# A change to a kernel

A Trainium2 kernel in Tile for eight cores. Each change is traced through the code before it is run; then its result is given, and at the end why.

## The inputs

From the reference program:

~~~python
D_MODEL = 1024
BATCH = 1
SEQ = 512
DEPTH = 2
GRID_W = 64
CTX_LEN = 256
EPS = 1e-6
NA_HEADS = 8
NA_HEAD_DIM = 64
NA_WIDTH = NA_HEADS * NA_HEAD_DIM
NA_KH = 8
NA_KW = 16
HG_HEADS = 4
HG_KEY_DIM = 128
HG_VAL_DIM = 128
HG_KEY = HG_HEADS * HG_KEY_DIM
HG_VAL = HG_HEADS * HG_VAL_DIM
HG_CHUNK = 32
D_FF = 2816
CONV_W = 3
N_EVEN = (DEPTH + 1) // 2
N_ODD = DEPTH // 2
EV_SIZES = [NA_WIDTH, NA_WIDTH, NA_WIDTH, HG_KEY, HG_KEY, HG_KEY, HG_VAL, HG_VAL]
EV_IN = sum(EV_SIZES)
EV_SPLITS = [int(s) for s in np.cumsum(EV_SIZES)[:-1]]
EV_MIX = NA_WIDTH + HG_VAL
kernel_name = "hybrid_na_hgrn2_shortconv_dit_block"
_drawn_inputs = setup_float32
def setup_float32(seed: int = 0) -> dict:
    key = jax.random.key(0)
    ks = jax.random.split(key, 24)
    f32 = jnp.float32
    nrm = lambda k, shape, s: jax.random.normal(k, shape, f32) * s
    D = D_MODEL
    return {
        "x": nrm(ks[0], (BATCH, SEQ, D), 1.0),
        "c": nrm(ks[1], (BATCH, D), 1.0),
        "ctx": nrm(ks[2], (BATCH, CTX_LEN, D), 1.0),
        "c_ctx": nrm(ks[3], (D,), 1.0),
        "ada_w": nrm(ks[4], (DEPTH, D, 6 * D), 0.5 * D ** -0.5),
        "ada_b": nrm(ks[5], (DEPTH, 6 * D), 0.02),
        "norm_mix_w": 1.0 + nrm(ks[6], (DEPTH, D), 0.02),
        "norm_ffn_w": 1.0 + nrm(ks[7], (DEPTH, D), 0.02),
        "ev_w_in": nrm(ks[8], (N_EVEN, D, EV_IN), D ** -0.5),
        "ev_w_out": nrm(ks[9], (N_EVEN, EV_MIX, D), EV_MIX ** -0.5),
        "na_rpb": nrm(ks[10], (N_EVEN, NA_HEADS, 2 * NA_KH - 1, 2 * NA_KW - 1), 0.1),
        "hg_lb_logits": nrm(ks[11], (N_EVEN + 1, 2, HG_KEY), 0.1),
        "hg_norm_w": 1.0 + nrm(ks[12], (N_EVEN, HG_VAL), 0.02),
        "od_w_in": nrm(ks[13], (N_ODD, D, 3 * D), D ** -0.5),
        "od_conv_w": nrm(ks[14], (N_ODD, CONV_W, D), CONV_W ** -0.5),
        "od_conv_b": nrm(ks[15], (N_ODD, D), 0.02),
        "od_w_out": nrm(ks[16], (N_ODD, D, D), D ** -0.5),
        "ffn_w_up": nrm(ks[17], (DEPTH, D, 2 * D_FF), D ** -0.5),
        "ffn_conv_w": nrm(ks[18], (DEPTH, CONV_W, D_FF), CONV_W ** -0.5),
        "ffn_conv_b": nrm(ks[19], (DEPTH, D_FF), 0.02),
        "ffn_w_down": nrm(ks[20], (DEPTH, D_FF, D), D_FF ** -0.5),
        "final_norm_w": 1.0 + nrm(ks[21], (D,), 0.02),
    }
def setup_float32(seed=0):
    import zlib
    import numpy as np
    out = dict(_drawn_inputs(seed))
    spreads = {}
    factors = {'ctx': 2.713,
     'norm_mix_w': 4.603,
     'norm_ffn_w': 5.914,
     'na_rpb': 8.0,
     'hg_lb_logits': 8.0,
     'hg_norm_w': 8.0,
     'od_conv_b': 64.0,
     'ffn_conv_b': 8.0,
     'final_norm_w': 7.726}
    for name, (base, spread) in spreads.items():
        noise = np.random.default_rng([zlib.crc32(name.encode()), seed]).standard_normal(out[name].shape)
        drawn = base * np.exp(spread * noise) if base else spread * noise
        out[name] = __import__('jax').numpy.asarray(drawn.astype(out[name].dtype))
    for name, factor in factors.items():
        out[name] = (out[name] * factor).astype(out[name].dtype)
    return out
def setup_inputs():
    return {k: jnp.asarray(v).astype(jnp.bfloat16) for k, v in setup_float32(0).items()}
~~~

## The kernel

This version passes the check below. Parts that the changes do not touch are left out, as marked.

~~~python
import numpy as np
import ml_dtypes
import concourse.bass as bass
from concourse import mybir
BF = mybir.dt.bfloat16
F32 = mybir.dt.float32
I16 = mybir.dt.int16
ACT = mybir.ActivationFunctionType
OP = mybir.AluOpType
AX = mybir.AxisListType
G = [list(range(8))]
EPS = 1e-6
def input_shard_spec():
    return {}
def _consts():
    i = np.arange(128)
    ident = np.eye(128)
    anti = ident[::-1]
    s, t = i[:, None], i[None, :]
    same = (s // 32) == (t // 32)
    ind = np.zeros((128, 4))
    ind[i, i // 32] = 1
# ... lines 23 to 31 left out
    for d in range(2):
        le = (s <= t) if d == 0 else (s >= t)
        lt = (s > t) if d == 0 else (s < t)
        inc = le & same
        suf = lt & same
        m01 = np.full((128, 128), 1.0 if d == 0 else 0.0)
        m10 = np.full((128, 128), 0.0 if d == 0 else 1.0)
        par.append(np.concatenate([inc, suf, lt, m01, m10], 1).astype(np.float64))
    return fixed.astype(ml_dtypes.bfloat16), np.stack(par).astype(ml_dtypes.bfloat16)
def kernel(tc, ins, outs):
    nc = tc.nc
    out = outs[0]
    fixed_np, par_np = _consts()
    fixed_d = nc.inline_tensor(fixed_np, name="cfixed")
    par_d = nc.inline_tensor(par_np, name="cpar")
    pid = nc.partition_id()
    par = pid % 2
    head = pid // 2
    e4 = par * 4
    from contextlib import ExitStack
    es = ExitStack()
    with es:
        P = es.enter_context(tc.sbuf_pool(name="sb", bufs=1))
        PS = es.enter_context(tc.psum_pool(name="ps", bufs=8))
        DR = es.enter_context(tc.tile_pool(name="dr", bufs=1, space=bass.MemoryType.DRAM))
        es.enter_context(tc.manual_schedule(engines={mybir.EngineType.PE, mybir.EngineType.SP, mybir.EngineType.DVE, mybir.EngineType.Activation}))
        epst = P.tile([128, 1], F32, name="epst")
        nc.vector.memset(epst[:], EPS)
        def rsqrt(dst, src, n):
            nc.scalar.activation(out=dst, in_=src, func=ACT.Ln, bias=epst[0:dst.shape[0]], scale=1.0 / n)
            nc.scalar.activation(out=dst, in_=dst, func=ACT.Exp, scale=-0.5)
        def after(later, earlier):
            tc.add_manual_dep(later.ins, earlier.ins.name,
                              mybir.DependencyInfo(mybir.DependencyClass.Sync, mybir.DependencyReason.DATA), reason="weight stream order")
        def bank(dt=F32):
            n = 512 if dt == F32 else 1024
            return PS.tile([128, n], dt, tag="b", name="bk")
        fz = P.tile([128, 512], BF, name="fz")
        nc.vector.memset(fz[:], 0.5)
        def keep_warm(n, rhs=None, lhs=None):
            b = bank()
            rhs = fz[:] if rhs is None else rhs
            lhs = fz[:, 0:128] if lhs is None else lhs
            for _ in range(n):
                nc.tensor.matmul(out=b[:, 0:rhs.shape[-1]], lhsT=lhs, rhs=rhs, start=True, stop=True)
        keep_warm(9)
        cin = P.tile([128, 2, 8], BF, name="cin")
        nc.scalar.dma_start(out=cin[:, 0], in_=ins["c"].rearrange("b (p k) -> (b p) k", k=8))
        nc.sync.dma_start(out=cin[:, 1], in_=ins["c_ctx"].rearrange("(p k) -> p k", k=8))
        def table(name, dep=None):
            t = nc.scalar.preload_act_table_set(name)
            if dep is not None:
                after(t, dep)
            return t
        SIG, LNX, GEL, EXT = "sigmoid_and_others", "natural_log_exp_and_others", "gelu_and_others", "exp_and_others"
        table(SIG)
        aw = [ins["ada_w"][l].rearrange("(p k) n -> p k n", k=8) for l in range(2)]
        cst = P.tile([128, 516], BF, name="cst")
        nc.sync.dma_start(out=cst[:], in_=fixed_d[:, :])
        ident, anti, ones = cst[:, 0:128], cst[:, 128:256], cst[:, 256:384]
        ind, cmask = cst[:, 384:388], cst[:, 388:516].rearrange("p (j c) -> p j c", j=4)
        xt = P.tile([128, 6, 1024], BF, name="xt", tag="W0")
        def load_x(i):
            nc.sync.dma_start(out=xt[:, i:i + 2], in_=(ins["ctx"][0] if i == 4 else ins["x"][0, 128 * i:128 * i + 256]).rearrange("(i p) n -> p i n", p=128))
        load_x(4)
        load_x(0)
        adaA = P.tile([128, 8, 256], BF, name="adaA", tag="adaA")
        nc.sync.dma_start(out=adaA[:], in_=aw[0][:, :, bass.ds(pid * 256, 256)])
        vr1 = P.tile([128, 128], BF, name="vr1")
        nc.sync.dma_start(out=vr1[0:96], in_=ins["ada_b"].rearrange("l (r p) -> (l r) p", p=128))
        load_x(2)
        nc.sync.dma_start(out=vr1[96:112], in_=ins["norm_mix_w"].rearrange("l (r p) -> (l r) p", p=128))
        nc.sync.dma_start(out=vr1[112:128], in_=ins["norm_ffn_w"].rearrange("l (r p) -> (l r) p", p=128))
        lbl = P.tile([128, 2, 128], BF, name="lbl")
        lbv = ins["hg_lb_logits"].rearrange("a d n -> a (d n)")
        for a in range(2):
            nc.sync.dma_start(out=lbl[:, a], in_=lbv[a, bass.ds(par * 512 + head * 128, 128)].partition_broadcast(128))
        vr2 = P.tile([16, 128], BF, name="vr2")
        cvr = P.tile([8, 352], BF, name="cvr")
        rp = P.tile([1, 512], BF, name="rp")
        nc.gpsimd.memset(rp[:], 0.0)
        scr = DR.tile([1, 512], BF, name="scr")
        rt = P.tile([128, 8, 48], BF, name="rt")
        cpar = P.tile([128, 640], BF, name="cpar")
        sg = P.tile([128, 2, 8], F32, name="sg")
        sgi = nc.scalar.activation(out=sg[:], in_=cin[:], func=ACT.Sigmoid)
        sc = P.tile([128, 8, 2, 2], BF, name="sc")
        scv = sc[:].rearrange("p k a h -> p a k h")
        nc.vector.tensor_tensor(out=sg[:], in0=sg[:], in1=cin[:], op=OP.mult)
        nc.vector.tensor_copy(out=scv[:, :, :, 0], in_=sg[:])
        nc.vector.tensor_tensor(out=scv[:, :, :, 1], in0=sg[:], in1=scv[:, :, :, 0], op=OP.subtract)
        def ag(dst, src, name):
            with tc.collective(replica_groups=G, shared_outs=[dst], sems=1) as cc:
                (s,) = cc.sems
                cc.remote_dma_broadcast_einops(dst, src, remote_sem=s, repeat="R p f -> S p R f")
                cc.wait_inc(s, 16, acquire=[dst])
        def a2a(dst, src):
            with tc.collective(replica_groups=G, shared_outs=[dst], sems=1) as cc:
                (s,) = cc.sems
                cc.remote_dma_broadcast_einops(dst, src, remote_sem=s, rearrange="R P S F -> S P R F")
                cc.wait_inc(s, 16, acquire=[dst])
        vT = P.tile([128, 2, 128], F32, name="vT")
        def vecs(i, vr, n):
            b = bank(BF)
            nc.tensor.transpose(out=b[:, 0:n], in_=vr[:], identity=ident[0:n, 0:n])
            nc.vector.tensor_copy(out=vT[:, i, 0:n], in_=b[:, 0:n])
        cv = P.tile([128, 3, 8], F32, name="cv")
        adab = vT[:, 0, 0:96]
        nmw = vT[:, 0, 96:112].rearrange("p (l m) -> p l m", l=2)
        nfw = vT[:, 0, 112:128].rearrange("p (l m) -> p l m", l=2)
        fnw, hnw = vT[:, 1, 0:8], vT[:, 1, 8:12]
        odc = vT[:, 1, 12:16]
        fcw = cv[:, :, 0:6].rearrange("p j (l t) -> p l j t", l=2)
        fcb = cv[:, :, 6:8].rearrange("p j l -> p l j")
        def vec(name, n=8):
            return P.tile([128, n], F32, name=name)
        ss = P.tile([128, 6], F32, name="ss")
        rs = P.tile([128, 6], F32, name="rs")
        junk = P.tile([128, 1024], BF, name="junk", tag="hg0")
        junk2 = P.tile([128, 1024], BF, name="junk2", tag="hg1")
        table(LNX, sgi)
        dg = P.tile([128, 6, 128], BF, name="dg")
        def squares(i):
            nc.scalar.activation(out=junk[:], in_=xt[:, i], func=ACT.Square, accum_out=ss[:, i:i + 1])
            nc.vector.scalar_tensor_tensor(out=junk2[:], in0=xt[:, i + 1], scalar=1.0, in1=xt[:, i + 1], op0=OP.mult, op1=OP.mult, accum_out=ss[:, i + 1:i + 2])
            rsqrt(rs[:, i:i + 2], ss[:, i:i + 2], 1024)
        def diags(i):
            for ii in (i, i + 1):
                nc.vector.tensor_scalar(out=dg[:, ii], in0=ident, scalar1=rs[:, ii:ii + 1], scalar2=None, op0=OP.mult)
        squares(4)
        squares(0)
        diags(4)
        diags(0)
        keep_warm(4)
        keep_warm(8, xt[:, 4, 0:512])
        b = bank()
        for i in range(2):
            for k in range(8):
                nc.tensor.matmul(out=b[:, 4 * i:4 * i + 4], lhsT=adaA[:, k, 128 * i:128 * i + 128], rhs=sc[:, k].rearrange("p a h -> p (a h)"), start=(k == 0), stop=(k == 7))
        ma = P.tile([128, 4], F32, name="ma")
        mai = nc.vector.tensor_reduce(out=ma[:], in_=b[:, 0:8].rearrange("p (a h) -> p a h", h=2), axis=AX.X, op=OP.add)
        MA = P.tile([128, 8, 4], F32, name="MA")
        ag(MA[:], ma[:], "MA")
        cb4 = [bank() for _ in range(4)]
        for m in range(8):
            for i in range(2):
                o = 256 * (m // 4) + 128 * i
                nc.tensor.matmul(out=cb4[m % 4][:, o:o + 128], lhsT=xt[:, 4 + i, 128 * m:128 * m + 128], rhs=dg[:, 4 + i], start=True, stop=True)
        squares(2)
        vecs(0, vr1, 128)
        wi = P.tile([128, 8, 640], BF, name="wi", tag="wi")
        wiv = ins["ev_w_in"][0].rearrange("(k p) n -> p k n", p=128)
        for dst, n, off in ((384, 128, head * 128 + par * 512 + 2048), (512, 128, head * 128 + 3072),
                            (256, 128, head * 128 + 1536), (0, 64, pid * 64), (64, 64, pid * 64 + 512),
# ... lines 186 to 196 left out
        hnwS = P.tile([128, 1], BF, name="hnwS")
# ... lines 198 to 201 left out
        adaB0 = P.tile([128, 8, 512], BF, name="adaB0", tag="adaB0")
# ... lines 203 to 206 left out
        adaB1 = P.tile([128, 8, 768], BF, name="adaB1", tag="T0")
        nc.sync.dma_start(out=adaB1[:], in_=aw[1][:, :, bass.ds(pid * 768, 768)])
        xo = P.tile([128, 512], BF, name="xo")
        nc.sync.dma_start(out=xo[:], in_=ins["x"][0, bass.ds(head * 128, 128), bass.ds(par * 512, 512)])
        wo = P.tile([128, 8, 512], BF, name="wo", tag="wo")
        nc.sync.dma_start(out=wo[:], in_=ins["ev_w_out"][0].rearrange("(k p) n -> p k n", p=128)[:, :, bass.ds(par * 512, 512)])
        wu, wd = [None, None], [[None] * 3, [None] * 3]
        def load_up(l, h, gate=None):
            if h == 0:
                wu[l] = P.tile([128, 8, 704], BF, name=f"wu{l}", tag=("U0" if l == 0 else "T0"))
            v = ins["ffn_w_up"][l].rearrange("(k p) n -> p k n", p=128)
            d = nc.sync.dma_start(out=wu[l][:, :, 352 * h:352 * h + 352], in_=v[:, :, bass.ds(pid * 352 + 2816 * h, 352)])
            if gate is not None:
                after(d, gate)
        def load_down(l, j, gate=None):
            v = ins["ffn_w_down"][l].rearrange("(r q) n -> q r n", q=352)
            n = (128, 128, 96)[j]
            t = P.tile([128, 8, 512], BF, name=f"wd{l}{j}", tag=(("W0", "W1", "wi"), ("W2", "wo", "wd12"))[l][j])
            d = nc.sync.dma_start(out=t[0:n], in_=v[128 * j:128 * j + n, :, bass.ds(par * 512, 512)])
            if gate is not None:
                after(d, gate)
            wd[l][j] = t
        def load_odin(g, gate=None):
            ov = ins["od_w_in"][0].rearrange("(k p) (g n) -> p k g n", p=128, g=3)
            d = nc.sync.dma_start(out=wod[:, :, 128 * g:128 * g + 128], in_=ov[:, :, g, bass.ds(pid * 128, 128)])
            if gate is not None:
                after(d, gate)
        def load_odout():
            w = P.tile([128, 8, 512], BF, name="woo", tag="adaB0")
            nc.sync.dma_start(out=w[:], in_=ins["od_w_out"][0].rearrange("(k p) n -> p k n", p=128)[:, :, bass.ds(par * 512, 512)])
            return w
        SA = P.tile([128, 2, 16], F32, name="SA")
        MAv = MA[:].rearrange("p r (i a) -> p a r i", i=2)
        A0 = P.tile([128, 2, 8], F32, name="A0")
# ... lines 241 to 245 left out
        hT = P.tile([128, 8, 768], BF, name="hT", tag="W2")
        def evac_h(on_act, dst, src, A, Sh, m):
            if on_act:
                return nc.scalar.activation(out=dst, in_=src, func=ACT.Identity, bias=Sh[:, m:m + 1], scale=A[:, m:m + 1])
            else:
                return nc.vector.tensor_scalar(out=dst, in0=src, scalar1=A[:, m:m + 1], scalar2=Sh[:, m:m + 1], op0=OP.mult, op1=OP.add)
        def evac_c(m):
            o = 256 * (m // 4)
            evac_h(m % 2 == 0, hT[:, m, 512:768], cb4[m % 4][:, o:o + 256], Ac, Sc, m)
        diags(2)
        bx, lev = [], []
        for m in (0, 4, 1, 5, 2, 6, 3, 7):
            evac_c(m)
        keep_warm(2)
        for m in range(8):
            bx.append(bank())
# ... lines 262 to 278 left out
        lb = P.tile([128, 2, 128], F32, name="lb")
        nc.vector.tensor_tensor(out=lb[:, 0], in0=lbl[:, 0], in1=lbl[:, 1], op=OP.subtract)
        lb2 = P.tile([128, 128], F32, name="lb2")
        nc.scalar.activation(out=lb2[:], in_=lb[:, 0], func=ACT.Sigmoid, scale=-1.0)
        lb1 = lb2[:].unsqueeze(1).to_broadcast([128, 6, 128])
        sgn = P.tile([128, 6, 128], F32, name="sgn", tag="wod")
        sgq = P.tile([128, 4, 128], F32, name="sgq", tag="gs")
        kk = P.tile([128, 6, 128], F32, name="kk", tag="tg")
        lf = P.tile([128, 6, 128], BF, name="lf")
        qs = P.tile([128, 4, 128], BF, name="qs")
        vv = P.tile([128, 6, 128], BF, name="vv")
        kb = P.tile([128, 6, 128], BF, name="kb")
# ... lines 291 to 300 left out
        with tc.issue_after(tl.ins):
            nc.scalar.activation(out=lf[:, 0:4], in_=kk[:, 0:4], func=ACT.Ln, scale=-1.0, bias=1.0)
            llf = nc.scalar.activation(out=lf[:, 4:6], in_=kk[:, 4:6], func=ACT.Ln, scale=-1.0, bias=1.0)
        nc.gpsimd.tensor_copy(out=kb[:], in_=kk[:])
        hnwF = P.tile([128, 1], F32, name="hnwF")
        nc.gpsimd.tensor_scalar(out=hnwF[64:128], in0=hnwS[64:128], scalar1=0.5, scalar2=None, op0=OP.mult)
        nc.vector.tensor_copy(out=vv[:, 0:4].rearrange("p i n -> p (i n)"), in_=vk[:])
        with tc.issue_after(lkk.ins):
            vecs(1, vr2, 16)
            b = bank(BF)
            for j, n in ((0, 128), (1, 128), (2, 96)):
                nc.tensor.transpose(out=b[0:n, 8 * j:8 * j + 8], in_=cvr[:, 128 * j:128 * j + n], identity=ident[0:8, 0:8])
            nc.gpsimd.memset(cv[96:128, 2], 0.0)
            nc.vector.tensor_copy(out=cv[:, 0:2].rearrange("p j a -> p (j a)"), in_=b[:, 0:16])
            nc.vector.tensor_copy(out=cv[0:96, 2], in_=b[0:96, 16:24])
        bias = P.tile([128, 4, 8, 32], BF, name="bias")
        for j, eo in enumerate((16, 8, 8, 0)):
            nc.gpsimd.tensor_tensor(out=bias[:, j], in0=rt[:, :, eo:eo + 32], in1=cmask[:, j].unsqueeze(1).to_broadcast([128, 8, 32]), op=OP.add)
        lfx = lf[:, 0:4].rearrange("p i n -> p (i n)")
        flat = lambda t: t.rearrange("p i n -> p (i n)")
        b2, bc, b1 = bank(), bank(), bank()
        nc.tensor.matmul(out=b2[:], lhsT=tsuf, rhs=lfx, start=True, stop=True)
# ... lines 323 to 330 left out
        def lat_qk(k0, k1):
            for k in range(k0, k1):
                nc.tensor.matmul(out=pa[:], lhsT=wi[:, k, 0:128], rhs=hT[:, k, 0:512], start=(k == 0), stop=(k == 7))
        lat_qk(0, 3)
        E1 = P.tile([128, 4, 128], BF, name="E1")
        E1n = P.tile([128, 4, 128], BF, name="E1n")
        E2 = P.tile([128, 6, 128], BF, name="E2")
        D = P.tile([128, 16], F32, name="D")
        qe = P.tile([128, 4, 128], BF, name="qe")
        ke = P.tile([128, 4, 128], BF, name="ke")
        kd = P.tile([128, 6, 128], BF, name="kd")
# ... lines 342 to 349 left out
        S = P.tile([128, 16, 128], BF, name="S", tag="adaA")
        U = P.tile([128, 16, 128], F32, name="U", tag="W0")
# ... lines 352 to 359 left out
        for i in range(2):
            nc.tensor.matmul(out=b[:, 0:128], lhsT=kd[:, 4 + i], rhs=vv[:, 4 + i], start=(i == 0), stop=(i == 1))
        u4 = lambda i: ubs[i][:].rearrange("p (t n) -> p t n", t=4)
        nc.scalar.copy(out=Uv[:, 0], in_=u4(0))
        nc.vector.tensor_copy(out=Uv[:, 1], in_=u4(1))
# ... lines 365 to 372 left out
        qT = P.tile([64, 4, 8, 16], BF, name="qT")
        kT = P.tile([64, 768], BF, name="kT")
        vTt = P.tile([64, 768], BF, name="vTt")
        sendO = P.tile([128, 4, 2, 128], BF, name="sendO", tag="sd1")
# ... lines 377 to 381 left out
        def chain(j):
            ca = par * (15 - 2 * j) + j
            cb = par * (15 - 2 * (j + 1)) + j + 1
            nc.vector.scalar_tensor_tensor(out=S[:, bass.ds(cb, 1)].rearrange("p a n -> p (a n)"),
                                           in0=S[:, bass.ds(ca, 1)].rearrange("p a n -> p (a n)"),
                                           scalar=D[:, bass.ds(ca, 1)],
                                           in1=U[:, bass.ds(ca, 1)].rearrange("p a n -> p (a n)"), op0=OP.mult, op1=OP.add)
# ... lines 389 to 392 left out
        qkT = P.tile([128, 1024], BF, name="qkT")
# ... lines 394 to 401 left out
        def logits(j):
            lg = bank()
            qj = qT[:, j].rearrange("p r c -> p (r c)")
            nc.tensor.matmul(out=lg[:, 0:256].rearrange("p (r c) -> p r c", r=8), lhsT=qj, rhs=kTr[:, :, W0[j]:W0[j] + 32], start=True, stop=False, skip_group_check=True)
            nc.tensor.matmul(out=lg[:, 256:512], lhsT=qj, rhs=kT[:, 512:768], start=False, stop=False, skip_group_check=True)
            nc.tensor.matmul(out=lg[:, 0:256], lhsT=anti, rhs=bias[:, j].rearrange("p r c -> p (r c)"), start=False, stop=True, skip_group_check=True)
            lgs.append(lg)
        prs, dgs, nms, sms = [], [], [], []
        def row_max(j):
            nms.append(P.tile([128, 1], F32, name=f"nm{j}"))
            nc.vector.tensor_reduce(out=nms[j][:], in_=lgs[j][:], axis=AX.X, op=OP.max, negate=True)
        def row_exp(j):
            sms.append(P.tile([128, 1], F32, name=f"sm{j}"))
            prs.append(P.tile([128, 512], BF, name=f"pr{j}"))
            nc.scalar.activation(out=prs[j][:], in_=lgs[j][:], func=ACT.Exp, bias=nms[j][:], accum_out=sms[j][:])
        def row_norm(j):
            nc.vector.reciprocal(out=sms[j][:], in_=sms[j][:])
            dgs.append(P.tile([128, 128], BF, name=f"dj{j}"))
            nc.vector.tensor_scalar(out=dgs[j][:], in0=ident, scalar1=sms[j][:], scalar2=None, op0=OP.mult)
        vw = P.tile([128, 10, 64], BF, name="vw")
        sendA = P.tile([64, 4, 2, 128], BF, name="sendA", tag="sd0")
        def apply_v(j):
            pt = bank()
            for i in range(4):
                nc.tensor.matmul(out=pt[:, 128 * i:128 * i + 128], lhsT=prs[j][:, 128 * i:128 * i + 128], rhs=dgs[j][:], start=True, stop=True)
            prT = P.tile([128, 512], BF, name=f"prT{j}", tag=f"prT{j}")
            nc.scalar.copy(out=prT[:], in_=pt[:, 0:512])
            return prT
        def apply_v2(j, prT):
            o = 128 * (j % 2)
            for i in range(4):
                vi = 2 * j + i if i < 2 else 6 + i
                nc.tensor.matmul(out=pao[j // 2][0:64, o:o + 128], lhsT=vw[:, vi], rhs=prT[:, 128 * i:128 * i + 128], start=(i == 0), stop=(i == 3))
        def send_a(j):
            nc.vector.tensor_copy(
                out=sendA[0:64, :, 0].rearrange("p g (r c) -> p g r c", r=2)[:, :, :, 16 * j:16 * j + 16],
                in_=pao[j // 2][0:64, 128 * (j % 2):128 * (j % 2) + 128].rearrange("p (g r c) -> p g r c", g=4, r=2))
# ... lines 439 to 448 left out
        th = P.tile([128, 512], F32, name="th", tag="gs")
        nc.scalar.activation(out=th[64:128], in_=pb[64:128], func=ACT.Tanh, scale=0.5)
        vcp = P.tile([64, 8, 128], BF, name="vcp")
        for j in range(4):
            nc.gpsimd.tensor_copy(out=vcp[:, 2 * j:2 * j + 2].rearrange("p a (r c) -> p (a r) c", r=4), in_=vTr[:, :, W0[j]:W0[j] + 32])
        for j in range(4):
            row_norm(j)
            chain(7 + j)
        att = P.tile([128, 4, 128], BF, name="att")
        nc.gpsimd.memset(att[:], 0.0)
        b = bank()
        for i in range(4):
# ... lines 461 to 463 left out
        gx = P.tile([128, 512], F32, name="gx", tag="fg")
# ... lines 465 to 467 left out
        def ada2(i0, i1):
            for i in range(i0, i1):
                w = adaB0[:, :, 128 * i:128 * i + 128] if i < 4 else adaB1[:, :, 128 * i - 512:128 * i - 384]
                for k in range(8):
                    nc.tensor.matmul(out=ab[:, 2 * i:2 * i + 2], lhsT=w[:, k], rhs=sc[:, k, 0], start=(k == 0), stop=(k == 7))
# ... lines 473 to 483 left out
        mb = P.tile([128, 10], F32, name="mb")
        mbi = nc.vector.tensor_reduce(out=mb[:], in_=ab[:, 0:20].rearrange("p (a h) -> p a h", h=2), axis=AX.X, op=OP.add)
        nc.vector.scalar_tensor_tensor(out=gx[64:128], in0=th[64:128], scalar=1.0, in1=pb[64:128], op0=OP.add, op1=OP.mult)
        sendG = P.tile([128, 4, 2, 128], BF, name="sendG", tag="sd2")
# ... lines 488 to 508 left out
        wod = P.tile([128, 8, 384], BF, name="wod", tag="wod")
# ... lines 510 to 514 left out
        x1 = P.tile([128, 4, 128], F32, name="x1", tag="xr", bufs=2)
        b = bank(BF)
        for m in range(4):
            nc.tensor.transpose(out=b[:, 128 * m:128 * m + 128], in_=xo[:, 128 * m:128 * m + 128], identity=ident)
        nc.scalar.copy(out=x1[:].rearrange("p m t -> p (m t)"), in_=b[:, 0:512])
        MB = P.tile([128, 8, 10], F32, name="MB")
        recvG = P.tile([128, 8, 128], BF, name="recvG", tag="rc2")
        recvO = P.tile([128, 8, 128], BF, name="recvO", tag="rc1")
        recvA = P.tile([64, 8, 128], BF, name="recvA", tag="rc0")
        flat_ge = lambda t: t[:].rearrange("p g e f -> p (g e) f")
        with tc.collective(replica_groups=G, shared_outs=[MB[:], recvG[64:128], recvO[:], recvA[:]], sems=4) as cc:
            cc.remote_dma_broadcast_einops(MB[:], mb[:], remote_sem=cc.sems[0], repeat="R p f -> S p R f")
# ... lines 527 to 531 left out
        def a2a_many(dsts, srcs):
            with tc.collective(replica_groups=G, shared_outs=[d[:] for d in dsts], sems=len(dsts)) as cc:
                for i in range(len(dsts) + 1):
                    if i < len(dsts):
                        a = dsts[i].shape[0]
                        cc.remote_dma_broadcast_einops(dsts[i][:], flat_ge(srcs[i])[0:a], remote_sem=cc.sems[i], rearrange="R P S F -> S P R F")
                    if i > 0:
                        cc.wait_inc(cc.sems[i - 1], 16, acquire=[dsts[i - 1][:]])
        mod_ = P.tile([128, 4, 24], F32, name="mod")
        mod = mod_[:].rearrange("p a b -> p (a b)")
        nc.gpsimd.tensor_tensor(out=mod[:, 0:32].rearrange("p (r i) -> p r i", i=4), in0=MB[:, :, 0:4], in1=adab[:, 16:48].rearrange("p (r i) -> p r i", i=4), op=OP.add)
        nc.gpsimd.tensor_tensor(out=mod[:, 32:80].rearrange("p (r i) -> p r i", i=6), in0=MB[:, :, 4:10], in1=adab[:, 48:96].rearrange("p (r i) -> p r i", i=6), op=OP.add)
        shl = P.tile([128, 3, 8, 2], BF, name="shl")
        nc.gpsimd.tensor_copy(out=shl[:, :, :, 0], in_=mod_[:, 0:3, 8:16])
        nc.gpsimd.tensor_tensor(out=shl[:, :, :, 1], in0=mod_[:, 0:3, 8:16], in1=shl[:, :, :, 0], op=OP.subtract)
        scf = P.tile([128, 3, 8], F32, name="scf")
        nc.gpsimd.tensor_scalar(out=scf[:], in0=mod_[:, 0:3, 16:24], scalar1=1.0, scalar2=None, op0=OP.add)
        for i, w in enumerate((nfw[:, 0], nmw[:, 1], nfw[:, 1])):
            nc.gpsimd.tensor_tensor(out=scf[:, i], in0=scf[:, i], in1=w, op=OP.mult)
        own = P.tile([128, 8, 4], F32, name="own")
        nc.gpsimd.tensor_copy(out=own[:, 0:4], in_=mod_[:, :, bass.ds(e4, 4)])
        nc.gpsimd.tensor_copy(out=own[:, 4:7], in_=scf[:, :, bass.ds(e4, 4)])
        nc.gpsimd.tensor_copy(out=own[:, 7], in_=fnw[:, bass.ds(e4, 4)])
        ga = P.tile([128, 4, 4], F32, name="ga")
        nc.gpsimd.tensor_tensor(out=ga[:], in0=own[:, 0:4], in1=own[:, 4:8], op=OP.mult)
        ga_m, ga_f = (ga[:, 0], ga[:, 2]), (ga[:, 1], ga[:, 3])
        gate_m, gate_f = (own[:, 0], own[:, 2]), (own[:, 1], own[:, 3])
        A_f0, A_1, A_f1, A_fin = (own[:, 4 + i] for i in range(4))
        def shift_bias(i, tiles, name):
            b = bank()
            n = len(tiles)
            def part(n0, n1):
                for t in range(n0, n1):
                    w = tiles[t]
                    nn = w(0).shape[-1]
                    for k in range(8):
                        nc.tensor.matmul(out=b[0:nn, 2 * t:2 * t + 2], lhsT=w(k), rhs=shl[:, i, k], start=(k == 0), stop=(k == 7))
            def finish():
                r = vec(name, n)
                bv = b[:, 0:2 * n].rearrange("p (a h) -> p a h", h=2)
                if n == 3:
                    nc.vector.tensor_reduce(out=r[:], in_=bv, axis=AX.X, op=OP.add)
                else:
                    nc.gpsimd.memset(r[:], 0.0)
                    nc.vector.tensor_reduce(out=r[0:96], in_=bv[0:96], axis=AX.X, op=OP.add)
                    for t in (0, 3):
                        nc.vector.tensor_reduce(out=r[96:128, t:t + 2], in_=bv[96:128, t:t + 2], axis=AX.X, op=OP.add)
                return r
            return part, finish
        NJ = (128, 128, 96)
        OFF = (0, 128, 256, 352, 480, 608)
        def up_bias(l):
            part, fin = shift_bias(0 if l == 0 else 2, [(lambda k, i=i: wu[l][:, k, OFF[i]:OFF[i] + NJ[i % 3]]) for i in range(6)], f"ub{l}")
            return part, lambda: up_bias2(l, fin())
        def up_bias2(l, r):
            cbias = vec(f"cb{l}", 3)
# ... lines 588 to 592 left out
            for j in range(3):
                ap_ = P.tile([128, 514], BF, name=f"ap{l}{j}", tag=f"ap{l}{j}")
# ... lines 595 to 598 left out
        def scaled(xin, A):
            xa = P.tile([128, 4, 128], F32, name="xa", tag="xa")
            for m in range(4):
                nc.scalar.mul(xa[:, m], xin[:, m], A[:, m:m + 1])
            return xa
        gsh = P.tile([128, 4, 128], BF, name="gsh")
# ... lines 605 to 607 left out
        os_ = P.tile([128, 4, 128], F32, name="os", tag="tg")
        osq = P.tile([128, 4, 128], BF, name="osq")
        orr = P.tile([128, 4, 128], F32, name="orr", tag="fg")
        yh = P.tile([128, 4, 128], BF, name="yh")
        apk = P.tile([128, 4, 128], BF, name="apk", tag="apk")
# ... lines 613 to 615 left out
        for h in hv:
            osi = nc.vector.tensor_tensor(out=os_[:, h], in0=rO[:, h, 0], in1=rO[:, h, 1], op=OP.add)
        nc.vector.tensor_copy(out=apk[0:64], in_=rA[:, :, 0])
        nc.vector.tensor_copy(out=apk[64:128], in_=rA[:, :, 1])
        for h in hv:
            nc.scalar.activation(out=osq[:, h], in_=os_[:, h], func=ACT.Square)
        keep_warm(10)
        ub0p, ub0 = up_bias(0)
        ub0p(0, 2)
# ... lines 625 to 634 left out
        for h in hv:
            nc.vector.tensor_tensor(out=yh[:, h], in0=os_[:, h], in1=orr[:, h], op=OP.mult)
        xa1 = scaled(x1, A_f0)
        diag = P.tile([128, 6, 128], BF, name="diag")
        diago = P.tile([128, 3, 128], BF, name="diago")
# ... lines 640 to 644 left out
        def f0_loads(g):
            load_down(0, 0, g)
            load_down(0, 1)
            load_down(0, 2)
        def od_loads(g):
            load_up(1, 1, g)
            late.append(load_odout())
        def f1_loads(g):
            load_down(1, 0, g)
            load_down(1, 1)
            load_down(1, 2)
        def residual(kt, lhs, gate, gA, xin, xa, name, seq, grp, hook=None):
            xo_ = P.tile([128, 4, 128], F32, name=name, tag="xr", bufs=2)
            hb = P.tile([128, 4, 128], BF, name=name + "h", tag="nh")
            sq = P.tile([128, 4, 128], BF, name=name + "q", tag="nsq")
            pm = [bank() for _ in range(4)]
            n = len(kt)
            for step in seq:
                if callable(step):
                    step()
                    continue
                m, c = step
                for k in range(c * grp, c * grp + grp):
                    nc.tensor.matmul(out=pm[m][:, 0:128], lhsT=lhs(k, m), rhs=kt[k], start=(k == 0), stop=(k == n - 1))
                if c * grp + grp == n:
                    evs = [(hb, gA, xa), (xo_, gate, xin)]
                    if hook is not None and m == 3:
                        evs.reverse()
                    for o_, g_, x_ in evs:
                        nc.vector.scalar_tensor_tensor(out=o_[:, m], in0=pm[m][:, 0:128], scalar=g_[:, m:m + 1], in1=x_[:, m], op0=OP.mult, op1=OP.add)
                    nc.scalar.activation(out=sq[:, m], in_=xo_[:, m], func=ACT.Square)
                    if hook is not None:
                        hook(m, hb)
            return xo_, hb, sq
        rs_inst, lsd = [], []
        def gather(hb, sq, name, on_gather, first, fill=None):
            sb_ = bank()
            for m in range(4):
                if fill is not None:
                    fill(m)
                if m < 3:
                    nc.tensor.matmul(out=sb_[:, 0:1], lhsT=sq[:, m], rhs=ones[:, 0:1], start=(m == 0), stop=False)
            sl = P.tile([128, 1], F32, name=name + "sl", tag="sl")
            pieces = [P.tile([128, 8, 128], BF, name=f"{name}g{i}", tag=f"hg{i}") for i in range(4)]
            SSg = P.tile([128, 8, 1], F32, name=name + "ss", tag="ssg")
            with tc.collective(replica_groups=G, shared_outs=[p[:] for p in pieces] + [SSg[:]], sems=5) as cc:
                dst = [p[:] for p in pieces] + [SSg[:]]
                src = [hb[:, i] for i in range(4)] + [sl[:]]
                def rhs(i, e):
                    return pieces[i][:].rearrange("p (g e) t -> p e g t", e=2)[:, e]
                for i in range(5):
                    if i == 4:
                        cc.wait_inc(cc.sems[0], 16, acquire=[dst[0]])
                        first(rhs)
                        nc.tensor.matmul(out=sb_[:, 0:1], lhsT=sq[:, 3], rhs=ones[:, 0:1], start=False, stop=True)
                        on_gather(nc.vector.tensor_copy(out=sl[:], in_=sb_[:, 0:1]))
                    cc.remote_dma_broadcast_einops(dst[i], src[i], remote_sem=cc.sems[i], repeat="R p f -> S p R f")
                for i in range(1, 5):
                    cc.wait_inc(cc.sems[i], 16, acquire=[dst[i]])
            r = P.tile([128, 4], F32, name=name + "r", tag="nr")
            sv = SSg[:].rearrange("p (g e) t -> p g (e t)", e=2)
            nc.vector.tensor_tensor(out=r[:], in0=sv[:, :, 0], in1=sv[:, :, 1], op=OP.add)
            nc.scalar.activation(out=r[:], in_=r[:], func=ACT.Ln, bias=epst[:], scale=1.0 / 1024)
            rs_inst.append(nc.scalar.activation(out=r[:], in_=r[:], func=ACT.Exp, scale=-0.5))
            dr_ = P.tile([128, 4, 128], BF, name=name + "d", tag="ndr")
            for g in range(4):
                nc.vector.tensor_scalar(out=dr_[:, g], in0=ident, scalar1=r[:, g:g + 1], scalar2=None, op0=OP.mult)
            def spread():
                b = bank()
                nc.tensor.matmul(out=b[:], lhsT=ones, rhs=dr_[:].rearrange("p g t -> p (g t)"), start=True, stop=True)
                rb = P.tile([128, 512], F32, name=name + "rb", tag="gs")
                nc.scalar.copy(out=rb[:], in_=b[:])
                return rb
            return rhs, spread
        v4 = lambda t: t.rearrange("p (g t) -> p g t", g=4)
        DOWN = [(0, 0), (1, 0), (2, 0), (3, 0), (0, 1), (1, 1), (2, 1), (0, 2), (3, 1), (1, 2), (2, 2), (3, 2)]
        def ffn(l, xin, hb, sq, ub, A, name, on_gather, hook=None, fill=None):
            ups = [bank() for _ in range(6)]
            def mm(i, k, rhs):
                n = NJ[i % 3]
                return nc.tensor.matmul(out=v4(ups[i][0:n]), lhsT=wu[l][:, (k % 2) * 4 + k // 2, OFF[i]:OFF[i] + n], rhs=rhs(k // 2, k % 2), start=(k == 0), stop=(k == 7))
            ubs = []
            def first(rhs):
                ubs.extend(ub())
                for i in range(6):
                    mm(i, 0, rhs)
            rhs, spread = gather(hb, sq, name, on_gather, first, fill)
            r, cbias, aps = ubs
            if l == 0:
                for t in range(3):
                    nc.vector.tensor_scalar(out=diago[:, t], in0=ident, scalar1=odc[:, t:t + 1], scalar2=None, op0=OP.mult)
            table(GEL, rs_inst[-1])
            def tile_(i, k0=2, k1=8):
                for k in range(k0, k1):
                    mm(i, k, rhs)
            ges, sds, kts, cts = [None] * 3, [], [], [None] * 3
            def norm_a(j):
                n = NJ[j]
                nc.vector.tensor_tensor(out=aps[j][0:n, 1:513], in0=ups[j][0:n], in1=rs_[0:n], op=OP.mult)
            def tap(j, t):
                n = NJ[j]
                w = fcw[0:n, l, j, t:t + 1]
                if t == 0:
                    cts[j] = P.tile([128, 512], F32, name=f"{name}ct{j}", tag=("tg", "fg")[j])
                    nc.scalar.mul(cts[j][0:n], aps[j][0:n, 0:512], w)
                else:
                    nc.vector.scalar_tensor_tensor(out=cts[j][0:n], in0=aps[j][0:n, t:t + 512], scalar=w, in1=cts[j][0:n], op0=OP.mult, op1=OP.add)
            def gelu(j, src):
                n = NJ[j]
                ges[j] = P.tile([128, 512], BF, name=f"{name}ge{j}", tag=f"ge{j}")
                return nc.scalar.activation(out=ges[j][0:n], in_=src[0:n], func=ACT.Gelu, bias=cbias[0:n, j:j + 1])
            def conv(j):
                n = NJ[j]
                cb = bank()
                for t in range(3):
                    nc.tensor.matmul(out=cb[0:n], lhsT=diag[0:n, dmap[l, j, t], 0:n], rhs=aps[j][0:n, t:t + 512], start=(t == 0), stop=(t == 2))
                return gelu(j, cb)
            tvs = [None] * 3
            def value(j):
                n = NJ[j]
                tvs[j] = P.tile([128, 512], BF, name=f"{name}tv{j}", tag=f"tv{j}")
                nc.vector.tensor_tensor(out=tvs[j][0:n], in0=ups[3 + j][0:n], in1=rs_[0:n], op=OP.mult)
            def product(j):
                n = NJ[j]
                sd = P.tile([128, 4, 2, 128], BF, name=f"{name}sd{j}", tag=f"sd{j}")
                if n < 128:
                    nc.gpsimd.memset(sd[96:128], 0.0)
                nc.vector.scalar_tensor_tensor(out=sd[0:n, :, 0], in0=v4(tvs[j][0:n]), scalar=r[0:n, 3 + j:4 + j], in1=v4(ges[j][0:n]), op0=OP.add, op1=OP.mult)
                lsd.append(nc.vector.tensor_copy(out=sd[0:n, :, 1], in_=sd[0:n, :, 0]))
                sds.append(sd)
                kts.append(P.tile([128, 8, 128], BF, name=f"{name}rc{j}", tag=f"rc{j}"))
            for i in range(6):
                mm(i, 1, rhs)
            tile_(0, 2, 7)
            rs_ = spread()
            tile_(0, 7, 8)
            norm_a(0)
            tap(0, 0)
            tap(0, 1)
            tile_(1)
            norm_a(1)
            tap(1, 0)
            tap(0, 2)
            gelu(0, cts[0])
            tile_(3)
            value(0)
            tap(1, 1)
            product(0)
            tile_(2)
            norm_a(2)
            tap(1, 2)
            gelu(1, cts[1])
            tile_(4)
            value(1)
            tile_(5, 2, 5)
            gei = conv(2)
            tile_(5, 5, 8)
            product(1)
            value(2)
            product(2)
            a2a_many(kts, sds)
            if l == 0:
                load_up(1, 0, lsd[0])
            table(LNX, gei)
            xa = scaled(xin, A)
            kt = [kts[j][0:NJ[j], q] for j in range(3) for q in range(8)]
            return residual(kt, lambda k, m: wd[l][k // 8][0:NJ[k // 8], k % 8, 128 * m:128 * m + 128], gate_f[l], ga_f[l], xin, xa, name + "x", DOWN, 8, hook)
        x1b, hb, sq = residual([apk[:, i] for i in range(4)] + [yh[:, i] for i in range(4)], lambda k, m: wo[:, k, 128 * m:128 * m + 128], gate_m[0], ga_m[0], x1, xa1, "x1b", [(m, c) for m in range(4) for c in range(2)] + [(m, 2) for m in range(4)] + [(m, 3) for m in range(4)], 2)
        def fill0(m):
            if m < 3:
                keep_warm(1)
            ub0p(2 + m, 3 + m)
        x2, hb, sq = ffn(0, x1b, hb, sq, ub0, A_1, "f0", f0_loads, fill=fill0)
        obp, obf = shift_bias(1, [(lambda k, i=i: wod[:, k, 128 * i:128 * i + 128]) for i in range(3)], "ob")
        obp(0, 3)
        pp = [bank() for _ in range(3)]
        def om(i, k, rhs):
            nc.tensor.matmul(out=v4(pp[i][:]), lhsT=wod[:, (k % 2) * 4 + k // 2, 128 * i:128 * i + 128], rhs=rhs(k // 2, k % 2), start=(k == 0), stop=(k == 7))
        def om_first(rhs):
            for i in (2, 1):
                om(i, 0, rhs)
        rhs, spread = gather(hb, sq, "m1", od_loads, om_first)
        ob = obf()
        woo = late[0]
        om(0, 0, rhs)
        for i in (2, 1, 0):
            om(i, 1, rhs)
        for i in (2, 1, 0):
            for k in range(2, 8):
                if i == 1 and k == 3:
                    rs_ = spread()
                om(i, k, rhs)
        tu = P.tile([128, 512], BF, name="tu", tag="ge0")
        us = P.tile([128, 512], BF, name="us", tag="ge1")
        tcc = P.tile([128, 512], BF, name="tcc", tag="tv0")
        tb = P.tile([128, 512], BF, name="tb", tag="tv1")
        bs = P.tile([128, 512], BF, name="bs", tag="tv2")
        zp = P.tile([128, 514], BF, name="zp")
        nc.gpsimd.memset(zp[:, 0:1], 0.0)
        nc.gpsimd.memset(zp[:, 513:514], 0.0)
        nc.vector.tensor_tensor(out=tu[:], in0=pp[2][:], in1=rs_[:], op=OP.mult)
        nc.scalar.activation(out=us[:], in_=tu[:], func=ACT.Identity, bias=ob[:, 2:3])
        nc.vector.tensor_tensor(out=tcc[:], in0=pp[1][:], in1=rs_[:], op=OP.mult)
        nc.vector.scalar_tensor_tensor(out=zp[:, 1:513], in0=tcc[:], scalar=ob[:, 1:2], in1=us[:], op0=OP.add, op1=OP.mult)
        halves = (slice(0, 256), slice(256, 512))
        for h in halves:
            nc.vector.tensor_tensor(out=tb[:, h], in0=pp[0][:, h], in1=rs_[:, h], op=OP.mult)
            nc.scalar.activation(out=bs[:, h], in_=tb[:, h], func=ACT.Identity, bias=ob[:, 0:1])
        cb = bank()
        for t in range(3):
            nc.tensor.matmul(out=cb[:], lhsT=diago[:, t], rhs=zp[:, t:t + 512], start=(t == 0), stop=(t == 2))
        sd = P.tile([128, 4, 2, 128], BF, name="osd", tag="sd0")
        for i, h in enumerate(halves):
            g2 = slice(2 * i, 2 * i + 2)
            nc.vector.scalar_tensor_tensor(out=sd[:, g2, 0], in0=cb[:, h].rearrange("p (g t) -> p g t", g=2), scalar=odc[:, 3:4], in1=bs[:, h].rearrange("p (g t) -> p g t", g=2), op0=OP.add, op1=OP.mult)
        nc.vector.tensor_copy(out=sd[:, :, 1], in_=sd[:, :, 0])
        ub1p, ub1f = up_bias(1)
        ub1p(0, 6)
        ub1_ = ub1f()
        ub1 = lambda: ub1_
        rc = P.tile([128, 8, 128], BF, name="orc", tag="rc0")
        a2a(rc[:], sd[:].rearrange("p g e f -> p (g e) f"))
        xa2 = scaled(x2, A_f1)
        keep_warm(5)
        x3, hb, sq = residual([rc[:, q] for q in range(8)], lambda k, m: woo[:, k, 128 * m:128 * m + 128], gate_m[1], ga_m[1], x2, xa2, "x3", [(m, 0) for m in range(4)], 8)
        fos = P.tile([128, 4, 128], BF, name="fos")
        def to_tokens(m, hb):
            b = bank(BF)
            nc.tensor.transpose(out=b[:, 0:128], in_=hb[:, m], identity=ident)
            nc.vector.tensor_copy(out=fos[:, m], in_=b[:, 0:128])
        def final_hook(m, hb):
            if m >= 1:
                to_tokens(m - 1, hb)
        x4, hb, sq = ffn(1, x3, hb, sq, ub1, A_fin, "f1", f1_loads, final_hook)
        SF = P.tile([128, 8, 1], F32, name="SF")
        fas = P.tile([128, 8, 512], BF, name="fas", tag="T0")
        to_tokens(3, hb)
        b = bank()
        for m in range(4):
            nc.tensor.matmul(out=b[:, 0:1], lhsT=sq[:, m], rhs=ones[:, 0:1], start=(m == 0), stop=(m == 3))
        sf = P.tile([128, 1], F32, name="sf")
        nc.vector.tensor_copy(out=sf[:], in_=b[:, 0:1])
        with tc.collective(replica_groups=G, shared_outs=[fas[:], SF[:]], sems=5) as cc:
            order = [(fas[:, :, 0:128], fos[:, 0]), (fas[:, :, 128:256], fos[:, 1]), (SF[:], sf[:]), (fas[:, :, 256:384], fos[:, 2]), (fas[:, :, 384:512], fos[:, 3])]
            for i, (d, o) in enumerate(order):
                cc.remote_dma_broadcast_einops(d, o, remote_sem=cc.sems[i], repeat="R p f -> S p R f")
            for i, (d, o) in enumerate(order):
                cc.wait_inc(cc.sems[i], 16, acquire=[d])
        rf = P.tile([128, 4], F32, name="rf")
        SFv = SF[:].rearrange("p (g e) o -> p g (e o)", e=2)
        nc.vector.tensor_tensor(out=rf[:], in0=SFv[:, :, 0], in1=SFv[:, :, 1], op=OP.add)
        rsqrt(rf[:], rf[:], 1024)
        fg_ = P.tile([128, 2, 4, 2, 256], BF, name="fg", tag="U0")
        for h in range(2):
            for g in range(4):
                src = fas[:, 2 * g:2 * g + 2, 256 * h:256 * h + 256]
                if g == 3:
                    nc.scalar.mul(fg_[:, h, g], src, rf[:, g:g + 1])
                else:
                    nc.vector.tensor_scalar(out=fg_[:, h, g], in0=src, scalar1=rf[:, g:g + 1], scalar2=None, op0=OP.mult)
                q = nc.gpsimd if g == 3 else nc.sync
                q.dma_start(out=out[0, 128 * g:128 * g + 128].rearrange("p (e h f) -> p h e f", e=2, h=2)[:, h], in_=fg_[:, h, g])
~~~

## The check

Each version is built for the chip and then run in the instruction-level simulator with its race detector on. The run must end, and the outputs must be finite and agree with the reference within bounds. A version can fail by a data race, a semaphore race, a deadlock, NaN or inf, wrong values, a read of memory that it has not written, or a refusal by the build. The simulator fills memory that was never written with NaN and refuses most reads of bytes that still belong to an earlier tile. Tile gives a tile its slot at its first write; tiles of one tag take their slots in the order in which the code first writes them, while other ready work may be reordered; a deadlock over slots is found when the kernel is built.

## Change 1, to the kernel above

~~~diff
--- before.py
+++ after.py
@@ -110,6 +110,8 @@
         cvr = P.tile([8, 352], BF, name="cvr")
         rp = P.tile([1, 512], BF, name="rp")
         nc.gpsimd.memset(rp[:], 0.0)
+        sd2 = P.tile([128, 4, 2, 128], BF, name="sd2")
+        nc.gpsimd.memset(sd2[96:128], 0.0)
         scr = DR.tile([1, 512], BF, name="scr")
         rt = P.tile([128, 8, 48], BF, name="rt")
         cpar = P.tile([128, 640], BF, name="cpar")
@@ -766,9 +768,7 @@
                 nc.vector.tensor_tensor(out=tvs[j][0:n], in0=ups[3 + j][0:n], in1=rs_[0:n], op=OP.mult)
             def product(j):
                 n = NJ[j]
-                sd = P.tile([128, 4, 2, 128], BF, name=f"{name}sd{j}", tag=f"sd{j}")
-                if n < 128:
-                    nc.gpsimd.memset(sd[96:128], 0.0)
+                sd = sd2 if j == 2 else P.tile([128, 4, 2, 128], BF, name=f"{name}sd{j}", tag=f"sd{j}")
                 nc.vector.scalar_tensor_tensor(out=sd[0:n, :, 0], in0=v4(tvs[j][0:n]), scalar=r[0:n, 3 + j:4 + j], in1=v4(ges[j][0:n]), op0=OP.add, op1=OP.mult)
                 lsd.append(nc.vector.tensor_copy(out=sd[0:n, :, 1], in_=sd[0:n, :, 0]))
                 sds.append(sd)
@@ -809,7 +809,7 @@
             xa = scaled(xin, A)
             kt = [kts[j][0:NJ[j], q] for j in range(3) for q in range(8)]
             return residual(kt, lambda k, m: wd[l][k // 8][0:NJ[k // 8], k % 8, 128 * m:128 * m + 128], gate_f[l], ga_f[l], xin, xa, name + "x", DOWN, 8, hook)
-        x1b, hb, sq = residual([apk[:, i] for i in range(4)] + [yh[:, i] for i in range(4)], lambda k, m: wo[:, k, 128 * m:128 * m + 128], gate_m[0], ga_m[0], x1, xa1, "x1b", [(m, c) for m in range(4) for c in range(2)] + [(m, 2) for m in range(4)] + [(m, 3) for m in range(4)], 2)
+        x1b, hb, sq = residual([apk[:, i] for i in range(4)] + [yh[:, i] for i in range(4)], lambda k, m: wo[:, k, 128 * m:128 * m + 128], gate_m[0], ga_m[0], x1, xa1, "x1b", [(m, c) for m in range(4) for c in range(2)] + [lambda: keep_warm(1)] + [(m, 2) for m in range(4)] + [(m, 3) for m in range(4)], 2)
         def fill0(m):
             if m < 3:
                 keep_warm(1)
@@ -878,12 +878,12 @@
         x4, hb, sq = ffn(1, x3, hb, sq, ub1, A_fin, "f1", f1_loads, final_hook)
         SF = P.tile([128, 8, 1], F32, name="SF")
         fas = P.tile([128, 8, 512], BF, name="fas", tag="T0")
-        to_tokens(3, hb)
         b = bank()
         for m in range(4):
             nc.tensor.matmul(out=b[:, 0:1], lhsT=sq[:, m], rhs=ones[:, 0:1], start=(m == 0), stop=(m == 3))
         sf = P.tile([128, 1], F32, name="sf")
         nc.vector.tensor_copy(out=sf[:], in_=b[:, 0:1])
+        to_tokens(3, hb)
         with tc.collective(replica_groups=G, shared_outs=[fas[:], SF[:]], sems=5) as cc:
             order = [(fas[:, :, 0:128], fos[:, 0]), (fas[:, :, 128:256], fos[:, 1]), (SF[:], sf[:]), (fas[:, :, 256:384], fos[:, 2]), (fas[:, :, 384:512], fos[:, 3])]
             for i, (d, o) in enumerate(order):
~~~

### Trace

1. The hunks, in order.
   - Hunk 1 adds `sd2 = P.tile([128, 4, 2, 128], BF, name="sd2")` in pool `P` (`bufs=1`, no `tag=`), with a GpSimd memset of `sd2[96:128]`.
   - Hunk 2, in `product`: j = 2 uses `sd2` instead of a fresh tile tagged `sd2`, and the per-layer memset goes. j = 0 and 1 keep tags `sd0` and `sd1`.
   - Hunk 3 puts `lambda: keep_warm(1)` into the first residual's `seq`, between the c = 0, 1 steps and the c = 2 steps. It takes one more PSUM bank of tag `b`.
   - Hunk 4 moves `to_tokens(3, hb)` after the `sf` copy. It touches one BF bank, `fos[:, 3]`, and the order on PE and DVE.

2. Hunk 1, the slot. Which tag does the new tile get? The call gives none, so the default is the tile's name. Both the Python variable and `name=` are `sd2`, so either reading gives `sd2`. The printed code fits untagged tiles going by name: `nms.append(P.tile([128, 1], F32, name=f"nm{j}"))` makes four tiles with `bufs=1`, and by name they get four tags, nm0 to nm3.

3. Who else uses tag `sd2`? The line `sendG = P.tile([128, 4, 2, 128], BF, name="sendG", tag="sd2")` does. In the earlier code the order on this slot was sendG, f0sd2, f1sd2, each short-lived. The new order of first writes is `sd2` (memset near the top), then sendG. The sizes match: 4·2·128·2 = 2048 bytes. With `bufs=1` there is exactly one slot.

4. When is `sd2` released? After all its accessors. These are the memset, `product(2)` in `ffn(0, ...)` and `product(2)` in `ffn(1, ...)`, and the remote sends that read it through `flat_ge(srcs[i])[0:a]` in both `a2a_many(kts, sds)` calls. The last is the layer 1 send, close to the end of the kernel.

5. Can sendG wait that long? Its first write comes after `gx` is formed, well before the collective that fills `recvG`. The lines writing and sending sendG are partly left out, but its declaration is printed and `recvG[64:128]` is among that collective's shared outputs. The residual that forms `x1b` takes `yh` and `apk` as inputs. `apk` is copied from `rA`, and `recvA` is filled by the same collective. `x1b` feeds `ffn(0, ...)`, which must run before `ffn(1, ...)`. So sendG's first write waits for the release of `sd2`, while that release waits for layer 1, which follows sendG. PE, SP, DVE and Activation also run in written order under `manual_schedule`, so nothing of layer 1 on DVE can pass a blocked write of sendG. This is a cycle over slots, found when the kernel is built.

6. Hunk 2, values. Are rows 96 to 127 covered? The memset writes partitions 96:128 once; each layer writes `sd2[0:n]` with n = 96, so the zeros persist. Layer 1's writes of rows 0:96 must follow layer 0's sends; that is a write after read on one tile, which Tile tracks. The send reads all 128 partitions, and all are written by then. `sd2` stays defined for both calls of the closure. The bytes would be right if the slot were free.

7. Hunk 3, banks. `residual` handles a callable with `step()` and `continue`, so the lambda is legal. At that point `pm` holds four banks and `up_bias(0)` holds one, opened by `ub0p(0, 2)`; the warm bank is a sixth of 8 among the printed holders. It has no reader and is released after its own matmul. Its matmul reads `fz`, fully set by `nc.vector.memset(fz[:], 0.5)`. The `pm` groups are open, but in other banks: two live tiles never share one, so its start flag clears nothing of theirs. The Trainium skill's page on PSUM limits that clearing to the written bank and quadrants.

8. Hunk 4. `to_tokens(3, hb)` needs `hb[:, 3]`, which was written in `residual`. The `sf` matmuls use their own bank, and `fos[:, 3]` is sent last, after the moved call. The DVE copy of `b` to `sf` needs nothing from the transpose, and the transpose needs nothing from `sf`, so the new order closes no loop.

9. Weighing. Hunks 3 and 4 are closed by the separate banks and by the send order. Hunk 2 reads only written bytes. The one fault is the name given in hunk 1: the long-lived tile occupies the single `sd2` slot that sendG must be given midway. It does not depend on timing, since the memset is written first and the tile's last use lies after sendG in the dataflow. The only doubt is whether the default tag shares a namespace with the explicit one; the stated rule says that equal tags share slots. The forecast is a slot deadlock at build time.

Verdict before the run: it deadlocks (chance of passing: 5 in 100).

### Result

The version deadlocked.

~~~text
concourse.bass_interp.DeadlockException: Deadlock detected!
Tile sendG_799 (needed by I-800, InstActivation from kernel.py::491) is waiting for a slot of tag 'sd2' of pool 'sb' (bufs=1); all of that tag's slots are held by sd2_148.
If the tiles on a line above must be live at the same time, raise bufs= for their tag or give some of them another tag.
Core 0, ins I-840, InstTensorCopy from kernel.py::502 deadlocked waiting for instruction I-800, InstActivation from kernel.py::491 to complete in instruction I-840
Core 0, ins I-841, InstTensorCopy from kernel.py::438 deadlocked waiting for instruction I-840, InstTensorCopy from kernel.py::502 to start in instruction I-841
Core 0, ins I-842, InstTensorCopy from kernel.py::438 deadlocked waiting for instruction I-841, InstTensorCopy from kernel.py::438 to start in instruction I-842
Core 0, ins I-843, InstTensorCopy from kernel.py::505 deadlocked waiting for instruction I-800, InstActivation from kernel.py::491 to start in instruction I-843
Core 0, ins I-844, InstLoadActFuncSet from kernel.py::82 deadlocked waiting for instruction I-843, InstTensorCopy from kernel.py::505 to complete in instruction I-844
Core 0, ins I-845, InstTensorCopy from kernel.py::507 deadlocked waiting for instruction I-843, InstTensorCopy from kernel.py::505 to complete in instruction I-845
Core 0, ins I-845, InstTensorCopy from kernel.py::507 deadlocked waiting for instruction I-842, InstTensorCopy from kernel.py::438 to start in instruction I-845
Core 0, ins I-846, InstTensorCopy from kernel.py::438 deadlocked waiting for instruction I-845, InstTensorCopy from kernel.py::507 to start in instruction I-846
Core 0, ins I-847, InstTensorCopy from kernel.py::438 deadlocked waiting for instruction I-846, InstTensorCopy from kernel.py::438 to start in instruction I-847
Core 0, ins I-848, InstTensorCopy from kernel.py::510 deadlocked waiting for instruction 
~~~

## Trying a fix

Steps 2 to 5 found it: sendG_799, first written by I-800, waits for the single slot of tag 'sd2' held by sd2_148. The message is cut at I-848. The repair here writes `sd2` first after sendG's use; moving both lines keeps one memset and adds no SBUF.

~~~diff
--- before.py
+++ after.py
@@ -111,6 +111,4 @@
         rp = P.tile([1, 512], BF, name="rp")
         nc.gpsimd.memset(rp[:], 0.0)
-        sd2 = P.tile([128, 4, 2, 128], BF, name="sd2")
-        nc.gpsimd.memset(sd2[96:128], 0.0)
         scr = DR.tile([1, 512], BF, name="scr")
         rt = P.tile([128, 8, 48], BF, name="rt")
@@ -811,4 +809,6 @@
             return residual(kt, lambda k, m: wd[l][k // 8][0:NJ[k // 8], k % 8, 128 * m:128 * m + 128], gate_f[l], ga_f[l], xin, xa, name + "x", DOWN, 8, hook)
         x1b, hb, sq = residual([apk[:, i] for i in range(4)] + [yh[:, i] for i in range(4)], lambda k, m: wo[:, k, 128 * m:128 * m + 128], gate_m[0], ga_m[0], x1, xa1, "x1b", [(m, c) for m in range(4) for c in range(2)] + [lambda: keep_warm(1)] + [(m, 2) for m in range(4)] + [(m, 3) for m in range(4)], 2)
+        sd2 = P.tile([128, 4, 2, 128], BF, name="sd2", tag="sd2")
+        nc.gpsimd.memset(sd2[96:128], 0.0)
         def fill0(m):
             if m < 3:
~~~

Now sendG takes slot `sd2` first and gives it up after its send, which needs nothing from the later tile; the memset then follows, before either `ffn` call. Both layers share the tile with its rows 96 to 127 still zero, and layer 1's writes wait for layer 0's send. No slot is added, so the space total stays that of the passing kernel. What remains is a fault hidden behind this one, in the extra warm bank or the moved `to_tokens(3, hb)`; neither looks likely. Chance of passing: 92 in 100.

The patched version passed the check.

The run confirms that the cycle is gone once sendG is written first. The patched version was not run on a chip. The patch cures the fault for the check. It gives up the early memset, which now waits for sendG's release as layer 0's did in the passing kernel. That sendG's send needs nothing later rests on left-out lines. The warm bank and the moved `to_tokens(3, hb)` passed only together.

## Why change 1 failed

Equal tags in a pool share their `bufs=` slots, and a slot goes to tiles in the order of their first writes; a tile keeps it until its last accessor. The rule comes from the builder's stated behaviour. Before the change every tile of this tag had its last use before the next one's first write, so the one slot could pass down the line.

On a chip. The build stops while the instructions are being ordered, so no program exists and nothing reaches a chip.

The trace in hindsight. Steps 2 to 5 decided it: default tag from the name, sendG on the same single slot, and a release that cannot come before sendG is written. Step 5's link through `recvA` does not by itself prove the last of these: `recvA` is a different buffer from `recvG`, and how `recvG` reaches `yh` is in left-out lines. Its other ground, the written order under `manual_schedule`, does, on Activation as well as on the DVE that it names: layer 1's `gelu` activations, whose `ges[2]` `product(2)` reads, queue behind the blocked activation. The recounts hold: 4·2·128·2 = 2048 bytes, and 4 + 1 + 1 = 6 printed bank holders. The result settles the doubt in step 9, whether a default tag and an explicit one share a namespace: they do here. The patched version keeps the shared tile, the warm matmul and the moved `to_tokens(3, hb)`, so steps 6 to 8 are borne out as far as the check goes.

To carry over. When a short-lived tile is hoisted to live across the kernel, look up the tag that its name gives by default and list every other tile with that tag. With `bufs=1`, any of them first written between the new tile's first write and its last use blocks for ever if that last use depends on it, through data or through the written order of an engine's queue.
